# Attention value mix: the prompt tile folded into the last query group of each head, with the probability and row-sum buffers laid out anew

A Trainium2 kernel in raw Bass, reviewed for correctness before it was run.

## The reference

~~~python
import jax, jax.numpy as jnp
from jax import lax
import numpy as np
D_MODEL = 1024
BATCH = 1
SEQ = 128
DEPTH = 2
DEC_BATCH = 1
DEC_SEQ = 1024
PAST_LEN = 128
GRID_W = 64
EPS = 1e-6
N_BRANCH = 3
FN_WIDTH = D_MODEL // 4
FN_GROUPS = 4
POOL_WINDOWS = (2, 4, 8, 16)
POOL_WIDTH = D_MODEL // 4
POOL_GC = POOL_WIDTH // len(POOL_WINDOWS)
N_HEADS = 8
QK_NOPE = D_MODEL // 16
QK_ROPE = D_MODEL // 32
V_DIM = D_MODEL // 16
Q_RANK = D_MODEL // 4
KV_RANK = D_MODEL // 8
ATT_WIDTH = N_HEADS * V_DIM
ROPE_THETA = 10000.0
Q_BLOCK = 128
IN_SIZES = (FN_WIDTH, FN_WIDTH, POOL_WIDTH, POOL_WIDTH, Q_RANK, KV_RANK, QK_ROPE, ATT_WIDTH, N_BRANCH * D_MODEL)
IN_WIDTH = sum(IN_SIZES)
kernel_name = "hybrid_fourier_pool_mla_diffusion_step"
def _rmsnorm(x, g):
    xf = x.astype(jnp.float32)
    r = lax.rsqrt(jnp.mean(xf * xf, axis=-1, keepdims=True) + EPS)
    return (xf * r).astype(x.dtype) * g
def _split_cols(p):
    parts, off = [], 0
    for s in IN_SIZES:
        parts.append(p[..., off:off + s])
        off += s
    return parts
def _axial_rope(L, dtype):
    rows = L // GRID_W
    t = jnp.arange(L)
    row = jnp.repeat(jnp.arange(rows), GRID_W).astype(jnp.float32)
    col = (t % GRID_W).astype(jnp.float32)
    half = QK_ROPE // 2
    freqs = ROPE_THETA ** (-jnp.arange(0, half, 2, dtype=jnp.float32) / half)
    ar = row[:, None] * freqs
    ac = col[:, None] * freqs
    cos = jnp.concatenate([jnp.cos(ar), jnp.cos(ar), jnp.cos(ac), jnp.cos(ac)], axis=-1)
    sin = jnp.concatenate([jnp.sin(ar), jnp.sin(ar), jnp.sin(ac), jnp.sin(ac)], axis=-1)
    return cos.astype(dtype), sin.astype(dtype)
def _rot_half(x):
    h = x.shape[-1] // 2
    return jnp.concatenate([-x[..., h:], x[..., :h]], axis=-1)
def _apply_rope(x, cos, sin):
    half = QK_ROPE // 2
    rx = jnp.concatenate([_rot_half(x[..., :half]), _rot_half(x[..., half:])], axis=-1)
    return x * cos + rx * sin
def _fourier_mix(u):
    B, L, _ = u.shape
    ug = u.reshape(B, L, FN_GROUPS, FN_WIDTH // FN_GROUPS).astype(jnp.float32)
    f = jnp.fft.fft2(ug, axes=(1, 3), norm="ortho").real
    return f.reshape(B, L, FN_WIDTH).astype(u.dtype)
def _pool_mix(u, pool_w, pool_scale):
    B, L, _ = u.shape
    uf = u.astype(jnp.float32)
    cs = jnp.concatenate([jnp.zeros((B, 1, POOL_WIDTH), jnp.float32), jnp.cumsum(uf, axis=1)], axis=1)
    t = jnp.arange(L)
    outs = []
    for gi, w in enumerate(POOL_WINDOWS):
        left = w // 2
        right = w - 1 - left
        lo = jnp.clip(t - left, 0, L - 1)
        hi = jnp.clip(t + right, 0, L - 1)
        cnt = (hi - lo + 1).astype(jnp.float32)
        csg = cs[..., gi * POOL_GC:(gi + 1) * POOL_GC]
        outs.append((csg[:, hi + 1] - csg[:, lo]) / cnt[None, :, None])
    pooled = (jnp.concatenate(outs, axis=-1) - uf).astype(u.dtype)
    pg = pooled.reshape(B, L, len(POOL_WINDOWS), POOL_GC)
    mixed = jnp.einsum('blgc,gcd->blgd', pg, pool_w).reshape(B, L, POOL_WIDTH)
    return mixed * pool_scale
def _block_attention(q, k, v):
    B, Lq, H, Dq = q.shape
    nb = Lq // Q_BLOCK
    qb = q.reshape(B, nb, Q_BLOCK, H, Dq).transpose(1, 0, 2, 3, 4)
    scale = Dq ** -0.5
    def one(qblk):
        s = jnp.einsum('bqhd,bkhd->bhqk', qblk, k, preferred_element_type=jnp.float32) * scale
        p = jax.nn.softmax(s, axis=-1).astype(v.dtype)
        return jnp.einsum('bhqk,bkhd->bqhd', p, v)
    o = lax.map(one, qb)
    return o.transpose(1, 0, 2, 3, 4).reshape(B, Lq, H, v.shape[-1])
def _layer(h, mod, w, rope, ctx):
    B, L, _ = h.shape
    shift, scale, gate = jnp.split(mod, 3, axis=-1)
    xn = _rmsnorm(h, w['norm_g']) * (1.0 + scale[..., None, :]) + shift[..., None, :]
    a_in, a_z, b_in, b_z, q_lat, kv_lat, k_rope, c_z, g_all = _split_cols(xn @ w['w_in'])
    ya = (_fourier_mix(a_in) * jax.nn.silu(a_z)) @ w['w_br_a']
    yb = (_pool_mix(b_in, w['pool_w'], w['pool_scale']) * jax.nn.silu(b_z)) @ w['w_br_b']
    q = (_rmsnorm(q_lat, w['q_norm_g']) @ w['w_q_up']).reshape(B, L, N_HEADS, QK_NOPE + QK_ROPE)
    q_nope, q_rope = q[..., :QK_NOPE], q[..., QK_NOPE:]
    ckv = _rmsnorm(kv_lat, w['kv_norm_g'])
    if rope is not None:
        cos, sin = rope
        q_rope = _apply_rope(q_rope, cos[:, None, :], sin[:, None, :])
        k_rope_p = _apply_rope(k_rope, cos, sin)
    else:
        k_rope_p = k_rope
    q_full = jnp.concatenate([q_nope, q_rope], axis=-1)
    if ctx is not None:
        ckv_all = jnp.concatenate([ckv, ctx[0]], axis=1)
        kr_all = jnp.concatenate([k_rope_p, ctx[1]], axis=1)
    else:
        ckv_all, kr_all = ckv, k_rope_p
    Lk = ckv_all.shape[1]
    kv = (ckv_all @ w['w_kv_up']).reshape(B, Lk, N_HEADS, QK_NOPE + V_DIM)
    k_nope, v = kv[..., :QK_NOPE], kv[..., QK_NOPE:]
    k = jnp.concatenate([k_nope, jnp.broadcast_to(kr_all[:, :, None, :], (B, Lk, N_HEADS, QK_ROPE))], axis=-1)
    o = _block_attention(q_full, k, v).reshape(B, L, ATT_WIDTH)
    yc = (o * jax.nn.silu(c_z)) @ w['w_br_c']
    g = jax.nn.sigmoid(g_all).reshape(B, L, N_BRANCH, D_MODEL)
    y = g[:, :, 0] * ya + g[:, :, 1] * yb + g[:, :, 2] * yc
    h_new = h + gate[..., None, :] * (y @ w['w_out'])
    return h_new, ckv, k_rope
def setup_inputs(seed: int = 0) -> dict:
    key = jax.random.key(seed)
    ks = jax.random.split(key, 24)
    f32 = jnp.float32
    def nrm(k, shape, s):
        return jax.random.normal(k, shape, f32) * s
    return {
        'x_prompt': nrm(ks[0], (BATCH, SEQ, D_MODEL), 1.0),
        'x_sample': nrm(ks[1], (DEC_BATCH, DEC_SEQ, D_MODEL), 1.0),
        'cache_ckv': nrm(ks[2], (DEC_BATCH, DEPTH, PAST_LEN, KV_RANK), 1.0),
        'cache_krope': nrm(ks[3], (DEC_BATCH, DEPTH, PAST_LEN, QK_ROPE), 1.0),
        'c': nrm(ks[4], (DEC_BATCH, D_MODEL), 1.0),
        'c_ctx': nrm(ks[5], (D_MODEL,), 1.0),
        'norm_g': 1.0 + nrm(ks[6], (DEPTH, D_MODEL), 0.02),
        'w_mod': nrm(ks[7], (DEPTH, D_MODEL, 3 * D_MODEL), 0.5 * D_MODEL ** -0.5),
        'b_mod': nrm(ks[8], (DEPTH, 3 * D_MODEL), 0.01),
        'w_in': nrm(ks[9], (DEPTH, D_MODEL, IN_WIDTH), D_MODEL ** -0.5),
        'pool_w': nrm(ks[10], (DEPTH, len(POOL_WINDOWS), POOL_GC, POOL_GC), POOL_GC ** -0.5),
        'pool_scale': 1.0 + nrm(ks[11], (DEPTH, POOL_WIDTH), 0.02),
        'q_norm_g': 1.0 + nrm(ks[12], (DEPTH, Q_RANK), 0.02),
        'w_q_up': nrm(ks[13], (DEPTH, Q_RANK, N_HEADS * (QK_NOPE + QK_ROPE)), Q_RANK ** -0.5),
        'kv_norm_g': 1.0 + nrm(ks[14], (DEPTH, KV_RANK), 0.02),
        'w_kv_up': nrm(ks[15], (DEPTH, KV_RANK, N_HEADS * (QK_NOPE + V_DIM)), KV_RANK ** -0.5),
        'w_br_a': nrm(ks[16], (DEPTH, FN_WIDTH, D_MODEL), FN_WIDTH ** -0.5),
        'w_br_b': nrm(ks[17], (DEPTH, POOL_WIDTH, D_MODEL), POOL_WIDTH ** -0.5),
        'w_br_c': nrm(ks[18], (DEPTH, ATT_WIDTH, D_MODEL), ATT_WIDTH ** -0.5),
        'w_out': nrm(ks[19], (DEPTH, D_MODEL, D_MODEL), D_MODEL ** -0.5),
        'final_norm_g': 1.0 + nrm(ks[20], (D_MODEL,), 0.02),
    }
def reference(x_prompt, x_sample, cache_ckv, cache_krope, c, c_ctx, norm_g, w_mod, b_mod, w_in, pool_w,
              pool_scale, q_norm_g, w_q_up, kv_norm_g, w_kv_up, w_br_a, w_br_b, w_br_c, w_out, final_norm_g):
    rope = _axial_rope(x_sample.shape[1], x_sample.dtype)
    hp, hs = x_prompt, x_sample
    ckv_list, kr_list = [], []
    for l in range(DEPTH):
        w = {'norm_g': norm_g[l], 'w_in': w_in[l], 'pool_w': pool_w[l], 'pool_scale': pool_scale[l],
             'q_norm_g': q_norm_g[l], 'w_q_up': w_q_up[l], 'kv_norm_g': kv_norm_g[l], 'w_kv_up': w_kv_up[l],
             'w_br_a': w_br_a[l], 'w_br_b': w_br_b[l], 'w_br_c': w_br_c[l], 'w_out': w_out[l]}
        mod_ctx = jax.nn.silu(c_ctx) @ w_mod[l] + b_mod[l]
        mod_lat = jax.nn.silu(c) @ w_mod[l] + b_mod[l]
        hp, ckv_l, kr_l = _layer(hp, mod_ctx, w, None, None)
        ckv_list.append(ckv_l)
        kr_list.append(kr_l)
        hs, _, _ = _layer(hs, mod_lat, w, rope, (cache_ckv[:, l], cache_krope[:, l]))
    y_prompt = _rmsnorm(hp, final_norm_g)
    y_sample = _rmsnorm(hs, final_norm_g)
    new_ckv = jnp.stack(ckv_list, axis=1)
    new_krope = jnp.stack(kr_list, axis=1)
    return (y_prompt, y_sample, new_ckv, new_krope)
_drawn_inputs = setup_inputs
def setup_inputs(seed=0):
    import zlib
    import numpy as np
    out = dict(_drawn_inputs(seed))
    spreads = {}
    factors = {'cache_ckv': 8.0,
     'cache_krope': 8.0,
     'norm_g': 2.944,
     'b_mod': 3.979,
     'pool_scale': 8.0,
     'q_norm_g': 8.0,
     'w_q_up': 2.746,
     'kv_norm_g': 2.918,
     'final_norm_g': 2.947}
    for name, (base, spread) in spreads.items():
        noise = np.random.default_rng([zlib.crc32(name.encode()), seed]).standard_normal(out[name].shape)
        drawn = base * np.exp(spread * noise) if base else spread * noise
        out[name] = __import__('jax').numpy.asarray(drawn.astype(out[name].dtype))
    for name, factor in factors.items():
        out[name] = (out[name] * factor).astype(out[name].dtype)
    return out
~~~

## The kernel before

This version passed the check below.

Parts that the change does not touch are left out, as marked.

~~~python
import numpy as np
from concourse import mybir
from concourse.alu_op_type import AluOpType as ALU
F32 = mybir.dt.float32
F32R = mybir.dt.float32r
ACT = mybir.ActivationFunctionType
AX = mybir.AxisListType
P = 128
D = 1024
DEPTH = 2
SEQ = 128
LAT = 1024
PAST = 128
TOK = LAT + SEQ
TT = TOK // P
KF = D // P
CH = 384
NCH = TOK // CH
CT = CH // P
HEADS = 8
NOPE, ROPE, VDIM = 64, 32, 64
QR, KVR = 256, 128
KEYS = LAT + PAST + SEQ
KS = KEYS // P
EPS = 1e-6
GRID_W = 64
WINDOWS = (2, 4, 8, 16)
COL_AIN, COL_AZ, COL_BIN, COL_BZ, COL_Q, COL_KV, COL_CZ, COL_G = 0, 256, 512, 768, 1024, 1280, 1440, 1952
LATENT = QR + KVR + 32
TOK_UNITS = tuple((COL_AIN + P * i, P) for i in range(2)) + tuple((COL_Q + P * i, min(P, LATENT - P * i)) for i in range(4))
FEAT_COLS = tuple(COL_BIN + P * i for i in range(2)) + tuple(COL_AZ + P * i for i in range(2)) \
    + tuple(COL_BZ + P * i for i in range(2)) + tuple(COL_CZ + P * i for i in range(4))
PAD = 8
SAMPLE0, PROMPT0, POOLW = PAD, PAD + LAT + 2 * PAD, LAT + SEQ + 4 * PAD
KVW = 224
def make_tables():
# ... lines 37 to 69 left out
    sign = np.tile(np.r_[-np.ones(8), np.ones(8)], 2)
# ... lines 71 to 77 left out
    for g, w in enumerate(WINDOWS):
        rows = slice(64 * (g % 2), 64 * (g % 2) + 64)
        for e, (start, length) in enumerate(((0, LAT), (LAT - PAD, LAT), (0, SEQ), (SEQ - PAD, SEQ))):
            pos = start + np.arange(PAD)
            lo = np.clip(pos - w // 2, 0, length - 1)
            hi = np.clip(pos + w - 1 - w // 2, 0, length - 1)
            edge[rows, g // 2, e] = w / (hi - lo + 1.0)
    return {"seq_dft": seq_dft, "chan_dft": chan, "rope_rows": rope_rows, "q_scale": q_scale,
            "edge": edge, "ident": np.eye(P), "vec_zero": np.zeros((P, 2, P))}
def bank_plan():
# ... lines 88 to 94 left out
    for l in range(DEPTH):
# ... lines 96 to 101 left out
        add(l, "chan", 0, 6, 6)
        add(l, "attn", 6, 2, len(attention_items()))
        add(l, "score", 0, 5, HEADS * (3 * TT - 2))
        add(l, "mixed", 5, 1, HEADS * GROUPS)
        add(l, "gate", 0, 3, 3 * 3 * KF)
        add(l, "branch", 3, 3, 3 * 3 * KF)
# ... lines 108 to 110 left out
        if l == 0:
            add(l, "last", 6, 2, len(LATER) - later(GATE_ROWS)[0])
        add(l, "out", 0, 6, 3 * TT)
        if l + 1 < DEPTH:
# ... lines 115 to 122 left out
GATE_ROWS = 17
BRANCH_TILES = ((0, 2), (2, 4), (4, 8))
LATER = [(0, m) for m in range(16, 24)] + [(l, m) for l in range(1, DEPTH) for m in range(24)]
OUT_COLS = ((0, 256), (256, 640), (640, 1024))
OUT_TILES = ((4, 6), (0, 3), (3, 6))
OUT_DEST = (0, 1, 2, 3, 4, 5, 0, 1)
NORM_IN_OUT = {5: (0, 0, 3), 6: (0, 3, 6), 7: (0, 6, 8)}
NORM_IN_ROWS = {1: 1, 4: 2}
def later(u):
    units = 3 * KF - 2
    return range(len(LATER) * min(u, units) // units, len(LATER) * min(u + 1, units) // units)
def later_item(n):
    n0 = later(GATE_ROWS)[0]
    return ("later", n) if n < n0 else ("last", n - n0)
TILES = HEADS * TT
GROUPS = 5
K_CHUNKS = ((0, 512), (512, 768), (768, 1280))
K_PLACES = (0, 512, 0)
def parts(m):
    return 1 if m % TT == 8 else 3
def score_item(m, c):
    h, j = divmod(m, TT)
    return h * (3 * TT - 2) + 3 * j + c
STEPS = TILES + 3
PE_STEP = (("turn", 0), ("score", 0), ("mix", 0), ("turn", 1), ("score", 1), ("mix", 1),
           ("turn", 2), ("score", 2), ("mix", 2))
DVE_STEP = (("beside", 0), ("unmix", 0), ("low", 0), ("sum", 0), ("max", 0), ("low", 1),
            ("max", 1), ("low", 2))
GATE_STEPS = (TILES - TT + 2, TILES - TT + 4)
BESIDE_STEPS = (1, 2, 3, 4, 5, 6)
def mix_slots(s):
    slots = [None, None, None]
    h, j = divmod(s, TT)
    if j in (3, 5, 7) and h < HEADS:
        slots[1], slots[2] = (h, (j - 3) // 2, (0, 1)), (h, (j - 3) // 2, (2, 3, 4))
    if j in (4, 6, 8) and h < HEADS:
        slots = [(h, (j - 4) // 2, (5,)), (h, (j - 4) // 2, (6, 7)), (h, (j - 4) // 2, (8,))]
    if h and j == 0:
        slots[1], slots[2] = (h - 1, 3, (0, 1)), (h - 1, 3, (2, 3, 4))
    if h and j == 1:
        slots = [(h - 1, 3, (5,)), (h - 1, 3, (6, 7)), (h - 1, 3, (8,))]
    if h and j == 2:
        slots[1] = (h - 1, 4, (0,))
    return slots
VALUE_PARTS = ((0, 9), (9, 10))
def new_values(s):
    h, j = divmod(s, TT)
    return (h // 2, j - 1) if h % 2 == 0 and 0 < h < HEADS and j in (1, 2) else None
def turned(m, c):
    if not 0 <= m < TILES:
        return None
    if parts(m) == 3:
        return c
    return 0 if c == 2 else None
def mixed_in(s):
    for slot in mix_slots(s):
        if slot and (slot[2][-1] == 8 or slot[1] == 4):
            return slot[:2]
    return None
def beside(s):
    h, j = divmod(s, TT)
    if j in BESIDE_STEPS and h + 1 < HEADS:
        n = BESIDE_STEPS.index(j)
        return [("qk"[n // 3], h + 1, n % 3)]
    return []
def attention_items():
    order = [(kind, 0, i) for kind in "kq" for i in range(3)]
    for s in range(STEPS):
        if 1 <= s <= TILES:
            order += [("t", s - 1, g) for g in range(parts(s - 1))]
        order += beside(s)
    return {key: n for n, key in enumerate(order)}
def hybrid_step(nc, x_prompt, x_sample, cache_ckv, cache_krope, c, c_ctx, norm_g, w_mod, b_mod, w_in,
# ... lines 196 to 213 left out
    def region(name):
        return Region(*starts[name])
    const = Region(at, 229344 - at)
    ident = const.put("ident", [P])
    kept_at = const.at
    q_scale = const.put("q_scale", [TOK])
    qtmp_at = const.at
    qtmp = const.put("q_value", [2, CH])
    ktmp = Region(qtmp_at, 4 * 2 * CH).put("key_value", [2 * CH])
    r = Region(qtmp_at, 1536)
    gq_rows = r.put("gq_rows", [QR])
    gkv_rows = r.put("gkv_rows", [KVR])
    pool_mat = const.put("pool_mat", [2, P])
    r = Region(kept_at, 4 * 2 * TOK)
    XB = r.put("branch_high_ab", [2, TOK], F32R)
    const.at = r.end
    gateB = Region(kept_at, 4 * 2 * TOK).put("gate_rows", [2, D])
    rope_at = const.at
    rope = const.put("rope", [2, 8, ROPE])
    rot_tmp = const.put("rot_tmp", [8, ROPE])
    r = Region(rope_at, 3072)
    rinvT = r.put("sum_inv_rows", [2, 2 * P])
    mixed_out = r.put("mixed_out", [2 * P])
    r = Region(rope_at, 3072)
    mod_sums = r.put("mod_sums", [2, 2, P])
    mod_pair = r.put("mod_pair", [2])
    rinvTp = const.put("sum_inv_prompt", [P])
    edge = const.put("edge", [2, 4, PAD])
    modT = const.put("modT", [2, 24, 2])
    scaleT = const.put("scaleT", [KF, 2])
    vecT = const.put("vecT", [84])
    silu_c = const.put("silu_c", [KF, 2])
    ssq = const.put("ssq", [CT])
    root = const.put("root", [CT])
    rinv = const.put("rinv", [CT])
    lat_ssq = const.put("lat_ssq", [2 * TT])
    lat_root = const.put("lat_root", [2 * TT])
    lat_rinv = const.put("lat_rinv", [2 * TT])
    negmax = const.put("negmax", [2])
    partmax = const.put("partmax", [2, 4])
    partsum = const.put("partsum", [2, 4])
    rowsum = const.put("rowsum", [2])
    sum_inv = const.put("sum_inv", [2])
    BR = region("br").put("branch", [KF, TOK])
    BS = region("br").put("branch_split", [KF, TOK], F32R)
# ... lines 259 to 266 left out
    XH = r.put("xn_high", [KF, TOK], F32R)
    XL = r.put("xn_low", [KF, TOK], F32R)
    r = region("xy")
    qhatT = r.put("qhatT", [2, TOK], F32R)
    V = r.put("values", [KS, HEADS * VDIM])
# ... lines 272 to 278 left out
    XR = r.put("spectrum", [2, 2, 6, P])
    H = region("r2").put("rows", [TT, D])
    Y = region("r2").put("merged", [KF, TOK])
# ... lines 282 to 287 left out
    r = region("r2")
    PT = r.put("probsT", [2, 2, 9, 2 * P], F32R)
    ws_raw = region("ws").put("ws_raw", [2, 2, KF, P])
    r = region("raw")
    dft_sd = r.put("dft_sd", [8, 256])
    U = r.put("dft_u", [8, 256])
    r = region("raw")
    P1 = r.put("probs1", [TOK])
    vh = r.put("head_values", [KS, 4, VDIM], F32R)
    PTp = r.put("probsT_prompt", [2, P], F32R)
    r = region("s")
    wq_raw = r.put("wq_raw", [2, HEADS * (NOPE + ROPE)])
    wkv_split = Region(r.at, 4 * HEADS * P).put("wkv_split", [HEADS, P], F32R)
    wkv = r.put("wkv", [HEADS, P])
    ckvT = r.put("ckvT", [KEYS], F32R)
    wq = r.put("wq_head", [2, 2, P], F32R)
    r = region("ws")
    qhat_low = r.put("qhat_low", [2, TOK], F32R)
    ckv_low = r.put("ckv_low", [KEYS], F32R)
# ... lines 307 to 322 left out
    PS = nc.alloc_psum_tensor("ps", [P, 8, 512], F32)
    sems = {}
    def S(name):
        if name not in sems:
            sems[name] = nc.alloc_semaphore(name)
# ... lines 328 to 331 left out
    SMALL = 16 * 13
    attn = attention_items()
    def item(l, phase, n):
        first, banks, start = plan[(l, phase)]
# ... lines 336 to 406 left out
    def raw_unit(n):
        if n in in_place:
            return ws_raw[:, in_place[n], 1]
        return raw[:, n % 4, :, 0:units[n][0][0][2].shape[-1]]
    split_no = {u: k for k, (u, _, _) in enumerate(split_plan)}
    split_k = {key: split_no[n] for key, n in unit_at.items() if n in split_no}
    def turned_place(m, gg, part):
        h, j = divmod(m, TT)
        if j == 8:
            return PTp[:, part:part + 1, :]
        return PT[:, (j // 2) % 2, part, 3 * gg:3 * gg + 3, (j % 2) * P:(j % 2) * P + P]
    def pair_values(pair, k0, k1):
        return V[:, k0:k1, pair * P:(pair + 1) * P].rearrange("p k (h v) -> p k h v", h=2)
    def sums_place(m):
        j = m % TT
        return rinvTp[:] if j == 8 else rinvT[:, (j // 2) % 2, (j % 2) * P:(j % 2) * P + P]
    def arrived(eng, n):
        eng.wait_ge(raw_in[n % 4], arrived_at[n])
    def load_units(sp, lo, hi):
        for n in range(lo, hi):
            srcs = units[n][0]
            if n >= 4:
                _, k, release = units[n - 4]
                if k is not None:
                    sp.wait_ge(S("split_low"), k + 1)
# ... lines 432 to 450 left out
    Y_PIECES = [(ch, j) for ch in range(NCH) for j in range(KF - 1)] + [(ch, KF - 1) for ch in range(NCH)]
# ... lines 452 to 458 left out
    def _(sp):
# ... lines 460 to 481 left out
        for l in range(DEPTH):
# ... lines 483 to 512 left out
            sp.dma_start(chan_dft[:], tab["chan_dft"]).then_inc(S("dft_in"), 16)
            filled(sp, l, "attn", attn[("k", HEADS - 1, 2)])
            load_units(sp, unit_at[("gate", l, 0)], unit_at[("gate", l, 1)] + 1)
            for u in range(2):
# ... lines 517 to 520 left out
            filled(sp, l, "score", (HEADS - 1) * (3 * TT - 2) - 1)
            sp.wait_ge(S("v_ready"), HEADS * (l + 1))
            back(XH, park_hi, 0, KF, "xn_high_back")
            back(XL, park_lo, 3, 4, "xn_back")
            filled(sp, l, "score", HEADS * (3 * TT - 2) - 1)
            back(XL, park_lo, 0, 3, "xn_back")
            back(XL, park_lo, 4, 6, "xn_back")
            filled(sp, l, "attn", attn[("t", TILES - 2, 2)])
            for ch in range(NCH):
                back(XL, park_lo, 6, KF, f"xn_back{ch}", ch)
            at_unit = unit_at[("gate", l, 1)] + 1
            filled(sp, l, "mixed", HEADS * GROUPS - 1)
            for u in range(2, 3 * KF):
                if u > 2:
                    filled(sp, l, "branch", 3 * (u - 3) + 2)
                    load_branch(sp, l, u - 1)
                load_units(sp, at_unit, unit_at[("gate", l, u)] + 1)
                at_unit = max(at_unit, unit_at[("gate", l, u)] + 1)
            filled(sp, l, "branch", 3 * (3 * KF - 3) + 2)
            load_branch(sp, l, 3 * KF - 1)
            load_units(sp, at_unit, unit_at[("out", l, 4)] + 1)
            y_low_done(sp, l, NCH - 1)
# ... lines 543 to 564 left out
    def _(act):
# ... lines 566 to 614 left out
        for l in range(DEPTH):
# ... lines 616 to 689 left out
            def exps(m, c):
                if c == 0:
                    act.wait_ge(S("negmax"), l * TILES + m + 1)
                    if m >= 2:
                        filled(act, l, "attn", attn[("t", m - 2, parts(m - 2) - 1)])
                n = score_item(m, c)
                b = filled(act, l, "score", n)
                w = CH if parts(m) == 3 else P
                a.activation((P0, P1)[m % 2][:, c * CH:c * CH + w], PS[:, b, 0:w], ACT.Exp,
                             bias=negmax[:, m % 2:m % 2 + 1], accum_out=partsum[:, m % 2, c:c + 1])\
                    .then_inc(bank_free[b], 1)
            def turned_high(m, gg):
                h, j = divmod(m, TT)
                b = filled(act, l, "attn", attn[("t", m, gg)])
                if m == 0 and gg == 0:
                    act.wait_ge(S("stored"), 32 * (l + 1))
                if gg == 0:
                    if j < 8 and h * 4 + j // 2 >= 2:
                        hh, gr = divmod(h * 4 + j // 2 - 2, 4)
                        filled(act, l, "mixed", hh * GROUPS + gr)
                    if j == 8 and h:
                        filled(act, l, "mixed", h * GROUPS - 1)
                n = parts(m)
                ins = a.activation(turned_place(m, gg, 0), PS[:, b, 0:n * P].rearrange("p (k c) -> p k c", k=n), ACT.Copy)
                if gg == n - 1:
                    if j < 8 and j % 2 == 0 and h * 4 + j // 2 >= 2:
                        hh, gr = divmod(h * 4 + j // 2 - 2, 4)
                        act.wait_ge(S("gated"), (l * HEADS + hh) * GROUPS + gr + 1)
                    if j == 8 and h:
                        act.wait_ge(S("gated"), (l * HEADS + h) * GROUPS)
                    ins = a.activation(sums_place(m), PS[:, b, CH:CH + P], ACT.Copy)
                ins.then_inc(S("pt_high"), 1)
            def lift(hh, gr):
                G = hh * GROUPS + gr
                w = 2 * P if gr < 4 else P
                b = filled(act, l, "mixed", G)
                if l * HEADS * GROUPS + G:
                    act.wait_ge(S("gated"), l * HEADS * GROUPS + G)
                rows = slice(VDIM * (hh % 2), VDIM * (hh % 2) + VDIM)
                lows = slice(VDIM * (1 - hh % 2), VDIM * (1 - hh % 2) + VDIM)
                a.activation(mixed_out[rows, 0:w], PS[lows, b, 0:w], ACT.Copy).then_inc(S("lifted"), 1)
            def beside_high(kind, h, i):
                if kind == "q":
                    sl = slice(i * CH, (i + 1) * CH)
                    read_out(act, l, "attn", attn[(kind, h, i)])
                    if h >= 2 and i == 0:
                        filled(act, l, "score", (h - 1) * (3 * TT - 2) - 1)
                    a.activation(qT[:, h % 2, 0, sl], qtmp[:, i % 2, :], ACT.Copy).then_inc(S("q_high"), 1)
                elif kind == "k":
                    b = filled(act, l, "attn", attn[(kind, h, i)])
                    c0, c1 = K_CHUNKS[i]
                    o = K_PLACES[i]
                    act.wait_ge(S("q_low"), (l * HEADS + h) * 3 + (3 if h else 0))
                    if i == 2:
                        act.wait_ge(S("k_low"), (l * HEADS + h) * 3 + 1)
                    elif l * HEADS + h:
                        act.wait_ge(S("k_low"), (l * HEADS + h) * 3)
                    a.activation(ktmp[0:NOPE, o:o + c1 - c0], PS[0:NOPE, b, 0:c1 - c0], ACT.Copy).then_inc(bank_free[b], 1)
            def values_high(pair, part):
                k0, k1 = VALUE_PARTS[part]
                if pair:
                    filled(act, l, "mixed", 2 * pair * GROUPS - 2 + part)
                else:
                    for n in (KS - 2, KS - 1):
                        read_out(act, l, "val", n)
                    filled(act, l, "seq", 11)
                a.activation(vh[:, k0:k1, 0:4:3, :], pair_values(pair, k0, k1), ACT.Copy).then_inc(S("v_high"), 1)
            for i in range(3):
                beside_high("k", 0, i)
            values_high(0, 0)
            values_high(0, 1)
            for i in range(3):
                beside_high("q", 0, i)
            for s in range(STEPS):
                if s and mixed_in(s - 1):
                    lift(*mixed_in(s - 1))
                for c in range(3):
                    if turned(s - 1, c) is not None:
# ... lines 768 to 772 left out
                            if it[0] == "q":
                                beside_high(*it)
                for it in beside(s):
                    if it[0] == "k":
                        beside_high(*it)
                if new_values(s):
                    values_high(*new_values(s))
                if s in GATE_STEPS:
                    split_high(("gate", l, GATE_STEPS.index(s)))
            lift(*mixed_in(STEPS - 1))
            def branch_tile_high(k):
                a.activation(branch_high(k), BR[:, k, :], ACT.Copy).then_inc(S("br_high"), 1)
            def branch_weights_high(u):
                k0, k1 = BRANCH_TILES[u // KF]
                act.wait_ge(S(f"branch_in{u % 2}"), 16 * (l * 3 * KF // 2 + u // 2 + 1))
                a.activation(wbr_high[:, u % 2, 0:k1 - k0, :], wbr[:, u % 2, 0:k1 - k0, :], ACT.Copy)\
                    .then_inc(S("wbr_high"), 1)
            act.wait_ge(S("q_low"), HEADS * 3 * (l + 1))
            branch_tile_high(0)
# ... lines 792 to 800 left out
            for n in range(24):
                if n == KF:
                    filled(act, l, "branch", 3 * KF - 1)
                    branch_tile_high(2)
                    branch_tile_high(3)
                    act.wait_ge(S("gated"), HEADS * GROUPS * (l + 1))
                    branch_tile_high(4)
                if n == KF + 1:
# ... lines 809 to 849 left out
    def _(pool):
# ... lines 851 to 868 left out
        for l in range(DEPTH):
# ... lines 870 to 897 left out
            for u in range(2, 10):
                split_low(("feat", l, u))
                if u in (2, 4, 5):
                    pool_windows(*{2: (0, 0), 4: (1, 0), 5: (1, 1)}[u])
            done = {"window": 6 * (l + 1), "q_low": l * HEADS * 3, "v_ready": l * HEADS, "gated": l * HEADS * GROUPS,
                    "split_low": split_k[("feat", l, 9)] + 1, "wkv_low": l + 1, "kr_ready": l,
                    "k_low": l * HEADS * 3}
            def own_done():
                for name, value in done.items():
                    if value:
                        pool.wait_ge(S(name), value)
            def values_low(pair, part):
                own_done()
                done["v_ready"] += 1
                pool.wait_ge(S("v_high"), l * HEADS + 2 * pair + part + 1)
                k0, k1 = VALUE_PARTS[part]
                g.tensor_tensor(vh[:, k0:k1, 1:3, :], pair_values(pair, k0, k1), vh[:, k0:k1, 0:4:3, :].bitcast(F32),
                                ALU.subtract).then_inc(S("v_ready"), 1)
            def q_low(h, i):
                own_done()
# ... lines 918 to 922 left out
            def k_split(h, i):
                own_done()
                n = (l * HEADS + h) * 3 + i
                done["k_low"] = n + 1
                read_out(pool, l, "attn", attn[("k", h, i)])
                c0, c1 = K_CHUNKS[i]
                x = ktmp[0:NOPE, K_PLACES[i]:K_PLACES[i] + c1 - c0]
                g.tensor_copy(kT[0:NOPE, h % 2, 0, c0:c1], x).then_inc(S("k_high"), 1)
                pool.wait_ge(S("k_high"), n + 1)
                g.tensor_tensor(kT[0:NOPE, h % 2, 1, c0:c1], x, kT[0:NOPE, h % 2, 0, c0:c1].bitcast(F32), ALU.subtract)\
                    .then_inc(S("k_low"), 1)
            def gated(hh, gr):
                own_done()
                done["gated"] += 1
                G = hh * GROUPS + gr
                w = 2 * P if gr < 4 else P
                rows = slice(VDIM * (hh % 2), VDIM * (hh % 2) + VDIM)
                x = BR[rows, 4 + hh // 2, gr * 2 * P:gr * 2 * P + w]
                m, gg = (hh * TT + 2 * gr + 1, 2) if gr < 4 else (hh * TT + 8, 0)
                pool.wait_ge(S("pt_high"), l * HEADS * (3 * TT - 2) + score_item(m, gg) + 1)
                sums = rinvT[rows, gr % 2, :] if gr < 4 else rinvTp[rows, :]
                g.tensor_tensor(x, sums, x, ALU.mult).then_inc(S("scaled"), 1)
                pool.wait_ge(S("scaled"), l * HEADS * GROUPS + G + 1)
                read_out(pool, l, "mixed", G)
                g.tensor_tensor(x, mixed_out[rows, 0:w], x, ALU.mult).then_inc(S("gated"), 1)
            def head_weights(h):
                own_done()
                done["wq_ready"] = l * HEADS + h + 1
                filled(pool, l, "attn", attn[("q", h - 2, 2)])
                for hi, lo, src in head_columns(h):
                    ins = g.tensor_copy(hi, src)
# ... lines 954 to 971 left out
            g.tensor_copy(kT[NOPE:, 1, :, :], kT[NOPE:, 0, :, :].bitcast(F32)).then_inc(S("kr_ready"), 1)
            for s in range(STEPS):
                group = mixed_in(s)
                new = new_values(s)
                if new:
                    values_low(*new)
                for kind, hh, i in beside(s):
                    if kind == "k":
                        k_split(hh, i)
                if group:
                    gated(*group)
                for kind, hh, i in beside(s):
                    if kind == "q":
                        q_low(hh, i)
                h, j = divmod(s, TT)
                if j == 7 and h + 2 < HEADS:
# ... lines 988 to 1036 left out
    def _(dve):
# ... lines 1038 to 1112 left out
        for l in range(DEPTH):
# ... lines 1114 to 1231 left out
            def query_values(h, i):
                b = filled(dve, l, "attn", attn[("q", h, i)])
                n = (l * HEADS + h) * 3 + i
                if n > 1:
# ... lines 1236 to 1240 left out
            for n in range(6):
                kt, part = n // 3, n % 3
                b = filled(dve, l, "chan", n)
                z = BR[:, kt, 0:LAT].rearrange("p (m r) -> p r m", r=8)
                pb = PS[:, b, :].rearrange("p (r m) -> p r m", r=4)
                if part == 0:
                    ins = v.tensor_tensor(z[:, 0:4, :], pb, z[:, 0:4, :], ALU.mult)
                elif part == 1:
                    v.tensor_tensor(z[:, 4, :], pb[:, 0, :], z[:, 4, :], ALU.mult)
                    for r3 in range(3):
# ... lines 1251 to 1261 left out
            def negmaxes(m):
# ... lines 1263 to 1265 left out
                v.tensor_reduce(negmax[:, m % 2:m % 2 + 1], partmax[:, m % 2, 0:parts(m)], AX.X, ALU.max, negate=True)\
                    .then_inc(S("negmax"), 1)
            def turned_low(m, gg):
                b = filled(dve, l, "attn", attn[("t", m, gg)])
                dve.wait_ge(S("pt_high"), l * HEADS * (3 * TT - 2) + score_item(m, gg) + 1)
                n = parts(m)
                v.tensor_tensor(turned_place(m, gg, 1), PS[:, b, 0:n * P].rearrange("p (k c) -> p k c", k=n),
                                turned_place(m, gg, 0).bitcast(F32), ALU.subtract).then_inc(bank_free[b], 1)
            def sum_inverses(m):
                read_out(dve, l, "score", score_item(m, parts(m) - 1))
                g = l * TILES + m
                v.tensor_reduce(rowsum[:, m % 2:m % 2 + 1], partsum[:, m % 2, 0:parts(m)], AX.X, ALU.add)\
                    .then_inc(S("rowsum"), 1)
                dve.wait_ge(S("rowsum"), g + 1)
                if m >= 2:
                    filled(dve, l, "attn", attn[("t", m - 2, parts(m - 2) - 1)])
                v.reciprocal(sum_inv[:, m % 2:m % 2 + 1], rowsum[:, m % 2:m % 2 + 1]).then_inc(S("sum_inv"), 1)
            def unmix(hh, gr):
                G = hh * GROUPS + gr
                g = l * HEADS * GROUPS + G
                w = 2 * P if gr < 4 else P
                b = filled(dve, l, "mixed", G)
                dve.wait_ge(S("lifted"), g + 1)
                rows = slice(VDIM * (hh % 2), VDIM * (hh % 2) + VDIM)
                v.tensor_tensor(mixed_out[rows, 0:w], PS[rows, b, 0:w], mixed_out[rows, 0:w], ALU.add)\
                    .then_inc(bank_free[b], 1)
            maxes(0, 0)
            maxes(0, 1)
            for s in range(STEPS):
                if s < TILES:
                    maxes(s, parts(s) - 1)
                    negmaxes(s)
                for what, c in DVE_STEP:
                    if what == "sum" and 1 <= s <= TILES:
                        sum_inverses(s - 1)
                    if what == "unmix" and s and mixed_in(s - 1):
                        unmix(*mixed_in(s - 1))
                    if what == "beside" and s:
                        for kind, hh, i in beside(s - 1):
                            if kind == "q":
                                query_values(hh, i)
                    if what == "max" and s + 1 < TILES and c < parts(s + 1) - 1:
                        maxes(s + 1, c)
                    if what == "low" and turned(s - 1, c) is not None:
                        turned_low(s - 1, turned(s - 1, c))
            unmix(*mixed_in(STEPS - 1))
            def split_low_beside(key):
                k = split_k[key]
                n, dest, _ = split_plan[k]
                dve.wait_ge(S("split_high"), k + 1)
                dve.wait_ge(S("split_low"), k)
                d = split_dest(dest)
                v.tensor_tensor(d[:, 1], raw_unit(n), d[:, 0].bitcast(F32), ALU.subtract).then_inc(S("split_low"), 1)
            def y_low(ch, j):
                sl = slice(ch * CH, (ch + 1) * CH)
# ... lines 1321 to 1336 left out
                        dve.wait_ge(S("y_sum"), 48 * l + q - 1)
                    dst = prod[:, q % 2, :]
                v.tensor_tensor(dst, PS[:, b, 0:CH], sig[:, ch, :], ALU.mult).then_inc(bank_free[b], 1)
            for k in range(2):
                branch_tile_low(k)
            for u in range(3 * KF):
                if l == 0:
                    for n in (later(u - 1) if u else ()):
                        later_modulation(n)
                    for n in later(u):
                        mod_products(n)
                for k in {KF: (2, 3, 4), KF + 1: (5,), 2 * KF: (6, 7)}.get(u, ()):
                    branch_tile_low(k)
                if u == GATE_ROWS:
                    for n in range(4):
                        b = filled(dve, l, "gbc", n)
                        v.tensor_copy(gateB[:, n // 2, (n % 2) * 512:(n % 2) * 512 + 512], PS[:, b, :])\
                            .then_inc(bank_free[b], 1)
                if u < 3 * KF - 1:
# ... lines 1356 to 1396 left out
    def _(pe):
        mm = nc.tensor.matmul
        def three_pass(out, wh, wl, xh, xl, first, last):
            mm(out, wh, xh, start=first, stop=False)
            mm(out, wh, xl, start=False, stop=False)
            return mm(out, wl, xh, start=False, stop=last)
        def mod_item(m):
            b = pe_takes(pe, 0, "mod", m)
            nu = unit_at[("mod", 0, m)]
            arrived(pe, nu)
            for k in range(KF):
                ins = mm(PS[0:2, b, 0:P], silu_c[:, k, :], raw[:, nu % 4, k, :], start=(k == 0), stop=(k == KF - 1))
            ins.then_inc(bank_full[b], 1)
        def mod_rows(n):
# ... lines 1411 to 1435 left out
        for l in range(DEPTH):
# ... lines 1437 to 1498 left out
            for n in range(12):
# ... lines 1500 to 1507 left out
                else:
                    mm(out, U[:, 2 * r, ks], seq_dft[:, r - 1, :], start=True, stop=False)
                    ins = mm(out, U[:, 2 * r + 1, ks], seq_dft[:, r + 2, :], start=False, stop=True)
                ins.then_inc(bank_full[b], 1)
            turn_keys(10, KVW - P)
            def beside_pe(kind, h, i):
                it = attn[(kind, h, i)]
                b = pe_takes(pe, l, "attn", it)
                if kind == "q":
                    if i == 0:
# ... lines 1518 to 1536 left out
            for n in range(6):
                kt, part = n // 3, n % 3
                b = pe_takes(pe, l, "chan", n)
                if part == 0:
                    mm(PS[:, b, :], cd, XR[:, kt, 0, 0:4, :], start=True, stop=False)
                    ins = mm(PS[:, b, :], sd, XR[:, kt, 1, 0:4, :], start=False, stop=True)
                elif part == 1:
                    for q in range(4):
                        out = PS[:, b, q * P:(q + 1) * P]
                        mm(out, cd, XR[:, kt, 0, 4 - q, :], start=True, stop=False)
                        ins = mm(out, nsd if q else sd, XR[:, kt, 1, 4 - q, :], start=False, stop=True)
                else:
                    mm(PS[:, b, 0:P], cd, XR[:, kt, 0, 5, :], start=True, stop=False)
                    ins = mm(PS[:, b, 0:P], sd, XR[:, kt, 1, 5, :], start=False, stop=True)
                ins.then_inc(bank_full[b], 1)
            def scores(m, c):
# ... lines 1553 to 1565 left out
                three_pass(PS[:, b, 0:P if j == 8 else CH], qT[:, u, 0, qs], qT[:, u, 1, qs], kT[:, u, 0, ks],
                           kT[:, u, 1, ks], True, True).then_inc(bank_full[b], 1)
            def turn(m, gg):
                read_out(pe, l, "score", score_item(m, gg))
                b = pe_takes(pe, l, "attn", attn[("t", m, gg)])
                for q in range(parts(m)):
                    ins = nc.tensor.transpose(PS[:, b, q * P:(q + 1) * P],
                                              (P0, P1)[m % 2][:, (3 * gg + q) * P:(3 * gg + q + 1) * P], ident[:])
                if gg == parts(m) - 1:
                    pe.wait_ge(S("sum_inv"), l * TILES + m + 1)
                    ins = nc.tensor.transpose(PS[:, b, CH:CH + P], sum_inv[:, m % 2:m % 2 + 1].broadcast_to([P, P]), ident[:])
                ins.then_inc(bank_full[b], 1)
            def mix(hh, gr, kts):
                G = hh * GROUPS + gr
                if kts[0] == 0:
                    pe_takes(pe, l, "mixed", G)
                    if gr in (0, 4):
                        pe.wait_ge(S("v_ready"), l * HEADS + 2 * (hh // 2) + (1 if gr == 0 else 2))
                w = 2 * P if gr < 4 else P
                b = item(l, "mixed", G)[0]
                for kt in kts:
                    if kt % 3 == 0:
                        for j in ((2 * gr, 2 * gr + 1) if gr < 4 else (8,)):
                            read_out(pe, l, "attn", attn[("t", hh * TT + j, kt // 3)])
                    if gr < 4:
                        sl, xh, xl = kt, PT[:, gr % 2, 0, kt, :], PT[:, gr % 2, 1, kt, :]
                    else:
                        sl, xh, xl = 9, PTp[:, 0, :], PTp[:, 1, :]
                    last = kt == 8 or gr == 4
                    vhl = vh[:, sl, 2 * (hh % 2):2 * (hh % 2) + 2, :].rearrange("p a v -> p (a v)")
                    mm(PS[:, b, 0:w], vhl, xh, start=(kt == 0 or gr == 4), stop=False)
                    ins = mm(PS[:, b, 0:w], vhl, xl, start=False, stop=last)
                if last:
                    ins.then_inc(bank_full[b], 1)
            for i in range(3):
                beside_pe("q", 0, i)
            for c in range(3):
                scores(0, c)
            def gate_high(ch):
                if ch == 0:
                    pe.wait_ge(S("split_low"), split_k[("gate", l, 0)] + 1)
                    pe.wait_ge(S("xn_high_back"), 16 * (l + 1))
                b = pe_takes(pe, l, "gate", ch)
                for part in range(2):
                    for k in range(KF):
                        mm(PS[:, b, 0:CH], bs[:, 4, part, k, :], XH[:, k, ch * CH:(ch + 1) * CH],
                           start=(part == 0 and k == 0), stop=False)
            def gate_low(ch):
                b = item(l, "gate", ch)[0]
                for k in range(KF):
                    ins = mm(PS[:, b, 0:CH], bs[:, 4, 0, k, :], XL[:, k, ch * CH:(ch + 1) * CH], start=False,
                             stop=(k == KF - 1))
                ins.then_inc(bank_full[b], 1)
            for s in range(STEPS):
                if s > TILES:
                    gate_high(s - TILES)
# ... lines 1622 to 1684 left out
_INS = ["x_prompt", "x_sample", "cache_ckv", "cache_krope", "c", "c_ctx", "norm_g", "w_mod", "b_mod", "w_in",
        "pool_w", "pool_scale", "q_norm_g", "w_q_up", "kv_norm_g", "w_kv_up", "w_br_a", "w_br_b", "w_br_c",
        "w_out", "final_norm_g"]
_OUTS = [(1, SEQ, D), (1, LAT, D), (1, DEPTH, SEQ, KVR), (1, DEPTH, SEQ, ROPE)]
def kernel(**inputs):
# ... lines 1690 to 1695 left out
    for name in _INS:
        a = _np.ascontiguousarray(inputs[name])
        arrays[f"in_{name}"] = a
        args.append(nc.dram_tensor(f"in_{name}", a.shape, _mybir.dt.from_np(a.dtype), kind="ExternalInput").ap())
    for name, a in make_tables().items():
        a = _np.ascontiguousarray(a, dtype=_np.float32)
        arrays[f"tab_{name}"] = a
        tab[name] = nc.dram_tensor(f"tab_{name}", a.shape, _mybir.dt.float32, kind="ExternalInput").ap()
    outs = [nc.dram_tensor(f"out_{i}", s, _mybir.dt.float32, kind="ExternalOutput").ap() for i, s in enumerate(_OUTS)]
    park = [nc.dram_tensor(n, s, _mybir.dt.float32).ap()
# ... lines 1706 to 1710 left out
~~~

## The change

Each head used five value-mix groups: four pairs of sample query tiles, and the prompt tile alone. The change makes it four by letting the last group carry the prompt tile as a third block of 128 columns in the same PSUM bank. One lift, one unmix and one `gated` step (two multiplies) per head then disappear, along with the extra pipeline slot. The row-sum buffers become an even buffer of two blocks and an odd buffer of three. These are fitted into the space of the old sums and the "raw" region, with extra `gated` waits where storage is now shared.

~~~diff
--- before.py
+++ after.py
@@ -134,9 +134,9 @@
 def later_item(n):
     n0 = later(GATE_ROWS)[0]
     return ("later", n) if n < n0 else ("last", n - n0)
 TILES = HEADS * TT
-GROUPS = 5
+GROUPS = 4
 K_CHUNKS = ((0, 512), (512, 768), (768, 1280))
 K_PLACES = (0, 512, 0)
 def parts(m):
     return 1 if m % TT == 8 else 3
@@ -159,11 +159,9 @@
         slots = [(h, (j - 4) // 2, (5,)), (h, (j - 4) // 2, (6, 7)), (h, (j - 4) // 2, (8,))]
     if h and j == 0:
         slots[1], slots[2] = (h - 1, 3, (0, 1)), (h - 1, 3, (2, 3, 4))
     if h and j == 1:
-        slots = [(h - 1, 3, (5,)), (h - 1, 3, (6, 7)), (h - 1, 3, (8,))]
-    if h and j == 2:
-        slots[1] = (h - 1, 4, (0,))
+        slots = [(h - 1, 3, (5,)), (h - 1, 3, (6, 7)), (h - 1, 3, (8, 9))]
     return slots
 VALUE_PARTS = ((0, 9), (9, 10))
 def new_values(s):
     h, j = divmod(s, TT)
@@ -175,9 +173,9 @@
         return c
     return 0 if c == 2 else None
 def mixed_in(s):
     for slot in mix_slots(s):
-        if slot and (slot[2][-1] == 8 or slot[1] == 4):
+        if slot and slot[2][-1] >= 8:
             return slot[:2]
     return None
 def beside(s):
     h, j = divmod(s, TT)
@@ -231,14 +229,14 @@
     rope_at = const.at
     rope = const.put("rope", [2, 8, ROPE])
     rot_tmp = const.put("rot_tmp", [8, ROPE])
     r = Region(rope_at, 3072)
-    rinvT = r.put("sum_inv_rows", [2, 2 * P])
-    mixed_out = r.put("mixed_out", [2 * P])
+    rinvT1 = r.put("sum_inv_rows_odd", [3 * P])
+    mixed_out = r.put("mixed_out", [3 * P])
     r = Region(rope_at, 3072)
     mod_sums = r.put("mod_sums", [2, 2, P])
     mod_pair = r.put("mod_pair", [2])
-    rinvTp = const.put("sum_inv_prompt", [P])
+    PTp_high = const.put("probsT_prompt_high", [P], F32R)
     edge = const.put("edge", [2, 4, PAD])
     modT = const.put("modT", [2, 24, 2])
     scaleT = const.put("scaleT", [KF, 2])
     vecT = const.put("vecT", [84])
@@ -293,9 +291,10 @@
     U = r.put("dft_u", [8, 256])
     r = region("raw")
     P1 = r.put("probs1", [TOK])
     vh = r.put("head_values", [KS, 4, VDIM], F32R)
-    PTp = r.put("probsT_prompt", [2, P], F32R)
+    PTp_low = r.put("probsT_prompt_low", [P], F32R)
+    rinvT0 = r.put("sum_inv_rows_even", [2 * P])
     r = region("s")
     wq_raw = r.put("wq_raw", [2, HEADS * (NOPE + ROPE)])
     wkv_split = Region(r.at, 4 * HEADS * P).put("wkv_split", [HEADS, P], F32R)
     wkv = r.put("wkv", [HEADS, P])
@@ -412,15 +411,17 @@
     split_k = {key: split_no[n] for key, n in unit_at.items() if n in split_no}
     def turned_place(m, gg, part):
         h, j = divmod(m, TT)
         if j == 8:
-            return PTp[:, part:part + 1, :]
+            return (PTp_high, PTp_low)[part][:].rearrange("p (k c) -> p k c", k=1)
         return PT[:, (j // 2) % 2, part, 3 * gg:3 * gg + 3, (j % 2) * P:(j % 2) * P + P]
     def pair_values(pair, k0, k1):
         return V[:, k0:k1, pair * P:(pair + 1) * P].rearrange("p k (h v) -> p k h v", h=2)
     def sums_place(m):
         j = m % TT
-        return rinvTp[:] if j == 8 else rinvT[:, (j // 2) % 2, (j % 2) * P:(j % 2) * P + P]
+        if j == 8:
+            return rinvT1[:, 2 * P:3 * P]
+        return (rinvT0, rinvT1)[(j // 2) % 2][:, (j % 2) * P:(j % 2) * P + P]
     def arrived(eng, n):
         eng.wait_ge(raw_in[n % 4], arrived_at[n])
     def load_units(sp, lo, hi):
         for n in range(lo, hi):
@@ -529,8 +530,9 @@
             for ch in range(NCH):
                 back(XL, park_lo, 6, KF, f"xn_back{ch}", ch)
             at_unit = unit_at[("gate", l, 1)] + 1
             filled(sp, l, "mixed", HEADS * GROUPS - 1)
+            sp.wait_ge(S("gated"), HEADS * GROUPS * (l + 1) - 1)
             for u in range(2, 3 * KF):
                 if u > 2:
                     filled(sp, l, "branch", 3 * (u - 3) + 2)
                     load_branch(sp, l, u - 1)
@@ -720,9 +722,9 @@
                     ins = a.activation(sums_place(m), PS[:, b, CH:CH + P], ACT.Copy)
                 ins.then_inc(S("pt_high"), 1)
             def lift(hh, gr):
                 G = hh * GROUPS + gr
-                w = 2 * P if gr < 4 else P
+                w = 2 * P if gr < 3 else 3 * P
                 b = filled(act, l, "mixed", G)
                 if l * HEADS * GROUPS + G:
                     act.wait_ge(S("gated"), l * HEADS * GROUPS + G)
                 rows = slice(VDIM * (hh % 2), VDIM * (hh % 2) + VDIM)
@@ -747,9 +749,9 @@
                     a.activation(ktmp[0:NOPE, o:o + c1 - c0], PS[0:NOPE, b, 0:c1 - c0], ACT.Copy).then_inc(bank_free[b], 1)
             def values_high(pair, part):
                 k0, k1 = VALUE_PARTS[part]
                 if pair:
-                    filled(act, l, "mixed", 2 * pair * GROUPS - 2 + part)
+                    filled(act, l, "mixed", 2 * pair * GROUPS - 1)
                 else:
                     for n in (KS - 2, KS - 1):
                         read_out(act, l, "val", n)
                     filled(act, l, "seq", 11)
@@ -778,9 +780,8 @@
                 if new_values(s):
                     values_high(*new_values(s))
                 if s in GATE_STEPS:
                     split_high(("gate", l, GATE_STEPS.index(s)))
-            lift(*mixed_in(STEPS - 1))
             def branch_tile_high(k):
                 a.activation(branch_high(k), BR[:, k, :], ACT.Copy).then_inc(S("br_high"), 1)
             def branch_weights_high(u):
                 k0, k1 = BRANCH_TILES[u // KF]
@@ -934,14 +935,14 @@
             def gated(hh, gr):
                 own_done()
                 done["gated"] += 1
                 G = hh * GROUPS + gr
-                w = 2 * P if gr < 4 else P
+                w = 2 * P if gr < 3 else 3 * P
                 rows = slice(VDIM * (hh % 2), VDIM * (hh % 2) + VDIM)
                 x = BR[rows, 4 + hh // 2, gr * 2 * P:gr * 2 * P + w]
-                m, gg = (hh * TT + 2 * gr + 1, 2) if gr < 4 else (hh * TT + 8, 0)
+                m, gg = (hh * TT + 2 * gr + 1, 2) if gr < 3 else (hh * TT + 8, 0)
                 pool.wait_ge(S("pt_high"), l * HEADS * (3 * TT - 2) + score_item(m, gg) + 1)
-                sums = rinvT[rows, gr % 2, :] if gr < 4 else rinvTp[rows, :]
+                sums = (rinvT0, rinvT1)[gr % 2][rows, 0:w]
                 g.tensor_tensor(x, sums, x, ALU.mult).then_inc(S("scaled"), 1)
                 pool.wait_ge(S("scaled"), l * HEADS * GROUPS + G + 1)
                 read_out(pool, l, "mixed", G)
                 g.tensor_tensor(x, mixed_out[rows, 0:w], x, ALU.mult).then_inc(S("gated"), 1)
@@ -1282,9 +1283,9 @@
                 v.reciprocal(sum_inv[:, m % 2:m % 2 + 1], rowsum[:, m % 2:m % 2 + 1]).then_inc(S("sum_inv"), 1)
             def unmix(hh, gr):
                 G = hh * GROUPS + gr
                 g = l * HEADS * GROUPS + G
-                w = 2 * P if gr < 4 else P
+                w = 2 * P if gr < 3 else 3 * P
                 b = filled(dve, l, "mixed", G)
                 dve.wait_ge(S("lifted"), g + 1)
                 rows = slice(VDIM * (hh % 2), VDIM * (hh % 2) + VDIM)
                 v.tensor_tensor(mixed_out[rows, 0:w], PS[rows, b, 0:w], mixed_out[rows, 0:w], ALU.add)\
@@ -1307,9 +1308,8 @@
                     if what == "max" and s + 1 < TILES and c < parts(s + 1) - 1:
                         maxes(s + 1, c)
                     if what == "low" and turned(s - 1, c) is not None:
                         turned_low(s - 1, turned(s - 1, c))
-            unmix(*mixed_in(STEPS - 1))
             def split_low_beside(key):
                 k = split_k[key]
                 n, dest, _ = split_plan[k]
                 dve.wait_ge(S("split_high"), k + 1)
@@ -1342,8 +1342,10 @@
             for u in range(3 * KF):
                 if l == 0:
                     for n in (later(u - 1) if u else ()):
                         later_modulation(n)
+                    if u == 0:
+                        dve.wait_ge(S("gated"), HEADS * GROUPS)
                     for n in later(u):
                         mod_products(n)
                 for k in {KF: (2, 3, 4), KF + 1: (5,), 2 * KF: (6, 7)}.get(u, ()):
                     branch_tile_low(k)
@@ -1578,25 +1580,24 @@
             def mix(hh, gr, kts):
                 G = hh * GROUPS + gr
                 if kts[0] == 0:
                     pe_takes(pe, l, "mixed", G)
-                    if gr in (0, 4):
-                        pe.wait_ge(S("v_ready"), l * HEADS + 2 * (hh // 2) + (1 if gr == 0 else 2))
-                w = 2 * P if gr < 4 else P
+                    if gr == 0:
+                        pe.wait_ge(S("v_ready"), l * HEADS + 2 * (hh // 2) + 1)
                 b = item(l, "mixed", G)[0]
                 for kt in kts:
                     if kt % 3 == 0:
-                        for j in ((2 * gr, 2 * gr + 1) if gr < 4 else (8,)):
-                            read_out(pe, l, "attn", attn[("t", hh * TT + j, kt // 3)])
-                    if gr < 4:
-                        sl, xh, xl = kt, PT[:, gr % 2, 0, kt, :], PT[:, gr % 2, 1, kt, :]
+                        for j in ((2 * gr, 2 * gr + 1) if kt < 9 else (8,)):
+                            read_out(pe, l, "attn", attn[("t", hh * TT + j, kt // 3 if kt < 9 else 0)])
+                    if kt < 9:
+                        out, xh, xl = PS[:, b, 0:2 * P], PT[:, gr % 2, 0, kt, :], PT[:, gr % 2, 1, kt, :]
                     else:
-                        sl, xh, xl = 9, PTp[:, 0, :], PTp[:, 1, :]
-                    last = kt == 8 or gr == 4
-                    vhl = vh[:, sl, 2 * (hh % 2):2 * (hh % 2) + 2, :].rearrange("p a v -> p (a v)")
-                    mm(PS[:, b, 0:w], vhl, xh, start=(kt == 0 or gr == 4), stop=False)
-                    ins = mm(PS[:, b, 0:w], vhl, xl, start=False, stop=last)
-                if last:
+                        pe.wait_ge(S("v_ready"), l * HEADS + 2 * (hh // 2) + 2)
+                        out, xh, xl = PS[:, b, 2 * P:3 * P], PTp_high[:], PTp_low[:]
+                    vhl = vh[:, kt, 2 * (hh % 2):2 * (hh % 2) + 2, :].rearrange("p a v -> p (a v)")
+                    mm(out, vhl, xh, start=kt in (0, 9), stop=False)
+                    ins = mm(out, vhl, xl, start=False, stop=kt >= 8)
+                if kts[-1] == (8 if gr < 3 else 9):
                     ins.then_inc(bank_full[b], 1)
             for i in range(3):
                 beside_pe("q", 0, i)
             for c in range(3):
~~~

## The check

The check is the build for the chip, then a run in the instruction-level simulator with its race detector on. The run must end, and the outputs must be finite and agree with the reference within bounds. The ways it can end:

A. it passes
B. a data race: two accesses to the same memory (SBUF, PSUM or DRAM) that nothing orders, a PSUM bank conflict among them
C. a semaphore race: a wait that different increments can meet, or an increment or clear that is not ordered with a wait and can change what the wait sees
D. deadlock or hang: instructions wait on each other for ever, whether the build finds the cycle, the simulator stops, or the run times out
E. NaN or inf turns up in an output or on the way
F. wrong values: finite, but they differ from the reference by more than the check allows
G. a read of memory that was never written or still holds another tile's data, or an access out of bounds
H. the build refuses the kernel: no space, an operand or instruction that the hardware rules do not allow, or a check of the builder such as low-precision accumulation
I. the chip stops the program with an error

## The review, before the run

**Slots and counts.** `mix_slots` closes group 3 of head h-1 at j=1 with `(8, 9)`. `mixed_in` recognises it through `slot[2][-1] >= 8`.
- The last group, (7, 3), closes at s=73. The loop's s=74 pass therefore does its `lift` and `unmix`, and removing both calls after the loop is right because `mixed_in(74)` is None.
- Each layer has 32 takes, `bank_full`, `lifted`, `bank_free`, `scaled` and `gated` events. All use `HEADS * GROUPS`, as does `bank_plan`.
- `kts[-1] == (8 if gr < 3 else 9)` fires exactly once per group.

**PSUM bank 5.** Tile kt=9 issues `start=True` into columns 256:384 after kt=8 has stopped columns 0:256. As the Trainium skill's page on PSUM states, a starting matmul clears written-bits over the whole bank but leaves the data. Nothing accumulates into 0:256 afterwards. The old "chan" part 1 already starts four groups in one bank in this way. All 384 columns are written before `lift` and `unmix` read them.

**Prompt probabilities.** Tile 8 is turned at j=0 of the next head, slot 2, and used at j=1, slot 2. The kt=9 path waits `read_out` on `("t", hh*TT+8, 0)` and `v_ready` at +2. Reuse in `turned_high` waits `filled(... h * GROUPS - 1)`, which now includes kt=9. `PTp_low` follows through `pt_high`.

**Values.** Both parts of `values_high` wait for item `2*pair*GROUPS - 1`, the last reader of the previous pair. PE finishes it at j=1, the same slot the old part 0 waited for. kt=9 needs only values and turns from earlier steps, so no cycle appears.

**Row sums.** Tiles 6, 7 and 8 land in `rinvT1` at 0, 128 and 256. `gated` reads `0:w` with w=384 and BR columns 768:1152, exactly TOK. Its `pt_high` wait is on tile 8, the last writer. Rewriting the odd buffer at (h, j=2) waits for gated (h-1, 3). Rewriting the prompt block waits for `(l*HEADS+h)*GROUPS`. The even buffer waits two groups back, as before.

**Space.**
- `rope_at`: 1536 + 1536 = 3072 bytes.
- raw: 4608 + 10240 + 512 + 1024 = 16384 bytes, the same as `dft_sd` plus `U`.
- `PTp_high` takes the 512 bytes of `rinvTp`.

**raw reuse.** `rinvT0` overlays `U`. ACT passes `filled(act, l, "seq", 11)` before its first write there. At the end, SP reloads raw after mixed item 31 and `gated >= 32*(l+1) - 1`. That count is reached when (7, 2), the last reader of `rinvT0`, is complete. P1, vh and `PTp_low` are covered by the mixed wait.

**rope_at reuse (least trusted).** `mod_sums` (0..2048) and `mod_pair` now overlie `rinvT1` and `mixed_out`, which Pool reads in gated (7, 3). Formerly the last lift waited for gated (7, 3), which ordered DVE behind it; that implicit order is gone. The new `dve.wait_ge(S("gated"), HEADS * GROUPS)` at u == 0 stands before the first `mod_products`, in the only layer that runs it. The Pool work it needs depends on an unmix that DVE has already issued, so it does not hang. At layer start every ACT write into the rope bytes comes no earlier than before.

**Other lost implicit order.** ACT's last lift now proves only gated (7, 2). BR tiles 4 to 7 are still guarded by the full `gated` wait before `branch_tile_high(4)`.

**Operands and numerics.** `turned_place` gives [128, 1, 128] through the rearrange and keeps F32R for both parts. The arithmetic per element is unchanged. The residual risk is in lines not shown that might touch raw or the rope bytes.

Chances: A 90%, B 4%, C 1%, D 2%, E 0.5%, F 1%, G 0.5%, H 1%, I 0%.

Forecast: A

## The result

The version passed the check.

## An earlier try

An earlier version of this change failed with a data race:

~~~text
RaceCondition: Single-core race (core 0)
WRITE(mod_sums_62) without proper synchronization with prior op READ(sum_inv_rows_odd_60) which is Pool instruction #225, but this WRITE is only synchronized with Pool instructions through #224.
Prior Instruction I-6298 :  PL TensorTensor wait:S[pt_high]>=200 out=[dt.float32@branch_81_set+598656:[[9216, 64], [1, 384]]] in=[dt.float32@sum_inv_rows_odd_60_set+24576:[[384, 64], [1, 384]], dt.float32@branch_81_set+598656:[[9216, 64], [1, 384]]] op=AluOpType.mult  update:S[scaled]++1
Current Instruction I-10340 : DVE TensorScalarPtr wait:S[raw_in2]>=144 out=[dt.float32@mod_sums_62_set:[[512, 128], [1, 128]]] in=[dt.float32@raw_88_set+2048:[[4096, 128], [1, 128]], dt.float32@silu_c_69_set:[[16, 128], [1, 1]]] op0=AluOpType.mult reverse0=False op1=AluOpType.bypass reverse1=False apply_transpose=False is_tensor_scalar_addr=False is_scalar_tensor_tensor=False is_tensor_tensor_scan=False negate_second_output=False  update:S[mod_sum]++1
~~~

From that version to this one:

~~~diff
--- before.py
+++ after.py
@@ -1337,18 +1337,20 @@
                         dve.wait_ge(S("y_sum"), 48 * l + q - 1)
                     dst = prod[:, q % 2, :]
                 v.tensor_tensor(dst, PS[:, b, 0:CH], sig[:, ch, :], ALU.mult).then_inc(bank_free[b], 1)
             for k in range(2):
                 branch_tile_low(k)
             for u in range(3 * KF):
                 if l == 0:
                     for n in (later(u - 1) if u else ()):
                         later_modulation(n)
+                    if u == 0:
+                        dve.wait_ge(S("gated"), HEADS * GROUPS)
                     for n in later(u):
                         mod_products(n)
                 for k in {KF: (2, 3, 4), KF + 1: (5,), 2 * KF: (6, 7)}.get(u, ()):
                     branch_tile_low(k)
                 if u == GATE_ROWS:
                     for n in range(4):
                         b = filled(dve, l, "gbc", n)
                         v.tensor_copy(gateB[:, n // 2, (n % 2) * 512:(n % 2) * 512 + 512], PS[:, b, :])\
                             .then_inc(bank_free[b], 1)
~~~

## Which parts matter

Each of these was run through the same check:

- the change without its part at lines 138 to 179 (from `GROUPS = 5`) of the kernel before: was refused by the build ("IndexError: slice (Some(1024), Some(1408), None) for dimension 2 is out of range [0, 1152] for [128, 8, 1152] /   line 1710, in kernel: hybrid_step(nc, *args, tab, *outs, *park) /   line 852, in hybrid_step: @block.gpsimd")

## Why

The riskiest place is the `rope_at` overlay. `mod_sums` (bytes 0 to 2048) shares storage with `rinvT1` (0 to 1536) and the start of `mixed_out` (1536 to 3072). Pool reads both in `gated`; DVE writes `mod_sums` in `mod_products`.

The earlier try decides this one. It lacked only the DVE wait, and a race stopped it. The Pool read named there waits `S[pt_high]>=200`, which is `score_item(71, 0) + 1` = 7·25 + 24 + 1 in layer 0. Its output offset 598656 is 64·9216 + 7·1152 + 768, and it reads 384 columns of `sum_inv_rows_odd`. It is therefore the first multiply of `gated(7, 3)`. The write is a `mod_sums` product on DVE.

The old order was indirect. The prompt lift, `G` = 39, waited `gated` ≥ 39, so group (7, 3) was done, and DVE's last `unmix` waited for that lift. The new last lift, `G` = 31, waits `gated` ≥ 31, which proves only (7, 2).

The fix is `dve.wait_ge(S("gated"), HEADS * GROUPS)` at `u == 0`. The 32nd `gated` increment comes from the second multiply. That multiply reads `mixed_out` and runs after the first through `scaled`, so both reads are covered. `later(0)` holds one item, since 32·1 // 22 = 1, so the first product really is at `u == 0`.

The wait cannot hang. DVE's `unmix(7, 3)` runs at s = 74 of the step loop, before the branch loop that holds the wait. Pool's `gated(7, 3)` needs that `unmix` and the row sums, and nothing DVE does after the wait.

The `raw` region is full: 4608 + 10240 + 512 + 1024 = 16384 bytes. The tool message shows the pitch of `raw` as 4096 floats, the same size. `rinvT0` lies over the end of `U`. ACT first passes `filled(act, l, "seq", 11)` in `values_high(0, 0)`, and only later writes sums.

At the far end SP waits `HEADS * GROUPS * (l + 1) - 1`, which means (7, 2) is done, the last reader of `rinvT0`. The wait for mixed item 31 alone does not show this. Through the one bank and the lift of item 30 it reaches only `gated` ≥ 30, which is (7, 1). Dropping the SP wait could put a reload of `raw` in danger of meeting that read; not run.

In the shared PSUM bank the prompt tile's `start=kt in (0, 9)` clears written-bits over the bank but not data (the Trainium skill, PSUM page). `(8, 9)` puts it after the last accumulation into columns 0 to 256. Issuing it between kt = 0 and kt = 8 would make a later pass overwrite partial sums; not run.

Slots and widths belong together. With `GROUPS = 5` and the old slots kept, the build refused the slice 1024 to 1408 of 1152. That is group 4 at 4·256 plus the new width 384. With four groups, the last slice is 768 to 1152.

The two calls after the loop had to go. `mixed_in(74)` is now `None`, and group (7, 3), closed at s = 73, is lifted and unmixed at s = 74.

The runs do not settle whether the SP wait is needed or which hidden lines add further order. The build refusal says nothing about races.

## On a chip

No run on a chip is shown, so timing and any gain from the removed group are open. The PSUM page says that a start clears the bits of the whole bank in the written quadrants without touching data, which supports the shared bank on trn2. For the float32r numerics on the chip, nothing is shown.

## The review in hindsight

The forecast was right. The deciding step was the paragraph on `rope_at`: "Formerly the last lift waited for gated (7, 3), which ordered DVE behind it; that implicit order is gone." It named this the least trusted place, then matched the lost order with the new DVE wait, its count, its position before the first `mod_products`, and the reason it cannot hang. The earlier try raced at exactly that pair of accesses, and this wait is the only difference.

The review also applied the same finding to ACT, noting that the last lift proves only (7, 2), and checked the full `gated` wait before `branch_tile_high(4)`. No real flaw shows. Its statement that ACT writes into the rope bytes no earlier than before is brief but can be checked. The old first writer there was tile 0's sums; now `rinvT1` is first written by tile 2, and `mixed_out` only by the first lift.

## What to carry to other kernels

When a change merges or removes a pipeline stage, list the waits in that stage and ask which later reuse of overlaid storage leaned on them. Here the last lift's wait had been ordering a different engine's write to another buffer, and removing the stage produced a race until a direct wait was added. Check that each such wait covers the last reader and stands before the first write to the shared bytes. Change a group count together with every slice width taken from it, since here the new width with the old count ran past the end of the tensor.
